# A change to a kernel

A Trainium2 kernel in Tile for eight cores. Each change is traced through the code before it is run; then its result is given, and at the end why.

## The inputs

From the reference program:

~~~python
D_MODEL = 1024
BATCH = 1
SEQ = 512
DEPTH = 1
MIX_WIDTH = D_MODEL
HEAD_DIM = 64
A_WIDTH = D_MODEL // 4
B_WIDTH = D_MODEL // 2
C_WIDTH = D_MODEL // 4
A_HEADS = A_WIDTH // HEAD_DIM
B_HEADS = B_WIDTH // HEAD_DIM
C_GROUPS = C_WIDTH // HEAD_DIM
IN_COLS = 2 * A_WIDTH + 3 * B_WIDTH + 2 * C_WIDTH
CHUNK = 128
MOBA_BLOCK = 256
MOBA_TOPK = 3
Q_BLK = 64
CONV_WIDTH = 31
MEM_LEN = 256
X_HEADS = 4
X_HEAD_DIM = D_MODEL // X_HEADS
D_FF = 4 * D_MODEL
EPS = 1e-6
kernel_name = "hymba_style_gmlp_moba_conformer_hybrid"
_drawn_inputs = setup_float32
def setup_float32(seed: int = 0) -> dict:
    key = jax.random.key(0)
    ks = jax.random.split(key, 24)
    f32 = jnp.float32
    L = DEPTH
    def nrm(k, shape, scale):
        return jax.random.normal(k, shape, f32) * scale
    def gain(k, shape):
        return 1.0 + 0.05 * jax.random.normal(k, shape, f32)
    return {
        "x": nrm(ks[0], (BATCH, SEQ, D_MODEL), 1.0),
        "mem": nrm(ks[1], (BATCH, MEM_LEN, D_MODEL), 1.0),
        "pre_mix_g": gain(ks[2], (L, D_MODEL)),
        "w_in": nrm(ks[3], (L, D_MODEL, IN_COLS), D_MODEL ** -0.5),
        "gate_ln_g": gain(ks[4], (L, A_WIDTH)),
        "gate_ln_b": nrm(ks[5], (L, A_WIDTH), 0.02),
        "w_s": nrm(ks[6], (L, A_HEADS, CHUNK, CHUNK), CHUNK ** -0.5),
        "b_s": nrm(ks[7], (L, A_HEADS, CHUNK), 0.02),
        "w_dw": nrm(ks[8], (L, CONV_WIDTH, C_WIDTH), CONV_WIDTH ** -0.5),
        "b_dw": nrm(ks[9], (L, C_WIDTH), 0.02),
        "conv_gn_g": gain(ks[10], (L, C_WIDTH)),
        "conv_gn_b": nrm(ks[11], (L, C_WIDTH), 0.02),
        "w_out": nrm(ks[12], (L, MIX_WIDTH, D_MODEL), MIX_WIDTH ** -0.5),
        "post_mix_g": gain(ks[13], (L, D_MODEL)),
        "pre_x_g": gain(ks[14], (L, D_MODEL)),
        "mem_g": gain(ks[15], (L, D_MODEL)),
        "w_xq": nrm(ks[16], (L, D_MODEL, D_MODEL), D_MODEL ** -0.5),
        "w_xkv": nrm(ks[17], (L, D_MODEL, 2 * D_MODEL), D_MODEL ** -0.5),
        "w_xo": nrm(ks[18], (L, D_MODEL, D_MODEL), D_MODEL ** -0.5),
        "post_x_g": gain(ks[19], (L, D_MODEL)),
        "pre_ffn_g": gain(ks[20], (L, D_MODEL)),
        "w_ff1": nrm(ks[21], (L, D_MODEL, D_FF), D_MODEL ** -0.5),
        "w_ff2": nrm(ks[22], (L, D_FF, D_MODEL), D_FF ** -0.5),
        "post_ffn_g": gain(ks[23], (L, D_MODEL)),
    }
def setup_float32(seed=0):
    import zlib
    import numpy as np
    out = dict(_drawn_inputs(seed))
    spreads = {}
    factors = {'gate_ln_g': 3.277, 'gate_ln_b': 6.839, 'b_s': 5.301, 'b_dw': 2.715, 'conv_gn_b': 5.599}
    for name, (base, spread) in spreads.items():
        noise = np.random.default_rng([zlib.crc32(name.encode()), seed]).standard_normal(out[name].shape)
        drawn = base * np.exp(spread * noise) if base else spread * noise
        out[name] = __import__('jax').numpy.asarray(drawn.astype(out[name].dtype))
    for name, factor in factors.items():
        out[name] = (out[name] * factor).astype(out[name].dtype)
    return out
def setup_inputs():
    return {k: jnp.asarray(v).astype(jnp.bfloat16) for k, v in setup_float32(0).items()}
~~~

## The kernel

This version passes the check below. Parts that the changes do not touch are left out, as marked.

~~~python
import numpy as np
import ml_dtypes
from concourse import bass, mybir
AXES = ("core_a", "core_b", "hbm")
G8 = [list(range(8))]
NEG = -1.0e30
EPS = 1e-6
def input_shard_spec():
    return {
        "w_ff1": (None, None, AXES),
        "w_ff2": (None, AXES, None),
    }
def _consts():
    bf = ml_dtypes.bfloat16
    i = np.arange(128)
    eye = np.eye(128)
    mask_q = np.where(i[None, :] <= i[:, None], 0.0, NEG)
    mask_k = np.where(i[:, None] <= i[None, :], 0.0, NEG)
    ones = np.ones((128, 128))
    mean = np.full((128, 128), 2.0 ** -10)
    blk64 = (i[:, None] // 64 == i[None, :] // 64) / 64.0
    blk8 = (i[:, None] // 8 == i[None, :] // 8) / 1024.0
    tril = (i[:, None] <= i[None, :]).astype(np.float64)
# ... lines 24 to 34 left out
    perm = np.zeros((8, 128, 128))
# ... lines 36 to 49 left out
def kernel(tc, ins, outs):
    nc = tc.nc
    bf = mybir.dt.bfloat16
    f32 = mybir.dt.float32
    AL = mybir.AluOpType
    AF = mybir.ActivationFunctionType
    ET = mybir.EngineType
    X = mybir.AxisListType.X
    V, S, T, P, Y = nc.vector, nc.scalar, nc.tensor, nc.gpsimd, nc.sync
# ... lines 59 to 68 left out
    def gate(later, earlier):
        tc.add_manual_dep(later.ins, earlier.ins.name,
                          mybir.DependencyInfo(mybir.DependencyClass.Sync, mybir.DependencyReason.DATA), reason="load order")
    with tc.sbuf_pool(name="sb", bufs=1) as sb, tc.sbuf_pool(name="wk", bufs=2) as wk, \
            tc.psum_pool(name="ps", bufs=1) as ps:
        def t(shape, dt, name):
            return sb.tile(shape, dt, name=name)
        def bank(name, shape=None):
            return ps.tile(shape or [128, 512], f32, tag="p", bufs=7, name=name)
        bsa = t([128, 8, 24], f32, "bsa")
# ... lines 79 to 82 left out
        oa = [t([128, 1024], bf, f"oa{c}") for c in range(4)]
        landing = [bsa, yall, kv, *x2a, *part, *oa]
        with tc.manual_schedule(engines={ET.PE, ET.Activation, ET.DVE, ET.SP, ET.Pool}), \
                tc.collective(replica_groups=G8, shared_outs=[b[:] for b in landing], sems=len(landing)) as cc:
            def exchange(dst, dst_ap, src_ap, **kw):
                j = next(n for n, b in enumerate(landing) if b is dst)
                inc = cc.remote_dma_broadcast_einops(dst_ap, src_ap, remote_sem=cc.sems[j], **kw)
                cc.wait_inc(cc.sems[j], inc, acquire=[dst[:]])
# ... lines 91 to 96 left out
            V.memset(warm[:], 0.0)
            V.memset(cvec[:], 0.0)
            V.memset(vecs[:], 0.0)
            S.dma_start(out=ca[:].rearrange("p a b -> p (a b)"), in_=c_ca[:, :])
            for i in (1, 3):
                S.dma_start(out=xt[i][:], in_=x_d[128 * i:128 * i + 128, :])
            S.preload_act_table_set("natural_log_exp_and_others")
            vec0 = t([8, 128], bf, "vec0")
            Y.dma_start(out=xt[0][:], in_=x_d[0:128, :])
# ... lines 106 to 121 left out
            cb = t([128, 8, 128], bf, "cb")
            mask_q, mask_k, mean_m, cen64, blk64, blk8, tril, sel = [cb[:, j, :] for j in range(8)]
            sele = t([128, 32], bf, "sele")
            Y.dma_start(out=cb[:].rearrange("p a b -> p (a b)"), in_=c_cb[:, :])
            for n, name in enumerate(["pre_mix_g", "post_mix_g", "pre_x_g", "mem_g", "post_x_g", "pre_ffn_g", "post_ffn_g"]):
                Y.dma_start(out=vecs[8 * n:8 * n + 8, :], in_=ins[name][0].rearrange("(k p) -> k p", p=128))
            qT = t([128, 512], bf, "qT")
            kT = t([128, 512], bf, "kT")
            Y.dma_start(out=qT[64:128, :], in_=c_qaug[:, :])
            Y.dma_start(out=kT[64:128, :], in_=c_kaug[ds(pid, 1), :, :].rearrange("a p t -> (a p) t"))
            xown = t([64, 1024], bf, "xown")
            Y.dma_start(out=xown[:], in_=x_d[ds(pid * 64, 64), :])
# ... lines 134 to 144 left out
            bs = t([128, 1], bf, "bs")
            P.dma_start(out=bs[:], in_=ins["b_s"][0][ds(qgrp, 1), :].rearrange("a t -> t a"))
            lng = t([128, 32], bf, "lng")
            lnb = t([128, 32], bf, "lnb")
            P.dma_start(out=lng[:], in_=ins["gate_ln_g"][0:1, ds(qid * 32, 32)].broadcast_to([128, 32]))
            P.dma_start(out=lnb[:], in_=ins["gate_ln_b"][0:1, ds(qid * 32, 32)].broadcast_to([128, 32]))
            wm = ps.tile([128, 512], f32, tag="w", bufs=1, name="wm")
            def heat(n):
                for _ in range(n):
                    T.matmul(wm[:], lhsT=warm[:, 0:128], rhs=warm[:], start=True, stop=True)
# ... lines 155 to 162 left out
            def x_stat(i):
                junk = wk.tile([128, 1024], bf, name="junk")
                acc = ss[i // 2][:, i % 2:i % 2 + 1]
                if i % 2 == 0:
                    V.scalar_tensor_tensor(junk[:], xt[i][:], 2.0 ** -10, xt[i][:], op0=AL.mult, op1=AL.mult, accum_out=acc)
                else:
                    S.activation(junk[:], xt[i][:], AF.Square, scale=1.0 / 32, accum_out=acc)
            def x_rstd(j):
                S.activation(ss[j][:], ss[j][:], AF.Ln, bias=EPS)
                S.activation(ss[j][:], ss[j][:], AF.Exp, scale=-0.5)
                for i in range(2):
                    V.tensor_scalar(dgr[2 * j + i][:], eye, ss[j][:, i:i + 1], None, op0=AL.mult)
            tr = {}
            def x_tr(i):
                pa, pb = bank("tr0"), bank("tr1")
                for k in range(8):
                    T.matmul((pa if k < 4 else pb)[:, 128 * (k % 4):128 * (k % 4) + 128], lhsT=xt[i][:, 128 * k:128 * k + 128],
                             rhs=dgr[i][:], start=(k % 4 == 0), stop=(k % 4 == 3), skip_group_check=True)
                tr[i] = pa, pb
            def x_out(i, h, by, ks=range(4)):
                c = slice(128 * i, 128 * i + 128)
                p = tr[i][h]
                if by is S:
                    for k in ks:
                        S.activation(hT[:, 4 * h + k, c], p[:, 128 * k:128 * k + 128], AF.Copy, scale=gmix[:, 4 * h + k:4 * h + k + 1])
                elif by is P:
                    S.activation(hT[:, 4 * h:4 * h + 4, c], p[:].rearrange("p (k t) -> p k t", k=4), AF.Copy)
                    P.tensor_tensor(hT[:, 4 * h:4 * h + 4, c], hT[:, 4 * h:4 * h + 4, c],
                                    gmix[:, 4 * h:4 * h + 4].unsqueeze(2).broadcast_to([128, 4, 128]), op=AL.mult)
                else:
                    lo, n = ks[0], len(ks)
                    by.tensor_tensor(hT[:, 4 * h + lo:4 * h + lo + n, c], p[:, 128 * lo:128 * (lo + n)].rearrange("p (k t) -> p k t", k=n),
                                     gmix[:, 4 * h + lo:4 * h + lo + n].unsqueeze(2).broadcast_to([128, n, 128]), op=AL.mult)
            va = bank("va")
            def va_mm(i):
                for k in range(8):
                    T.matmul(va[:, 128 * i:128 * i + 128], lhsT=hT[:, k, 128 * i:128 * i + 128], rhs=wva[:, k, :],
                             start=(i == 0 and k == 0), stop=(i == 3 and k == 7), skip_group_check=True)
            x_stat(0)
            x_stat(1)
            V.tensor_copy(gmix[:], gp0[:])
            x_rstd(0)
# ... lines 205 to 207 left out
            heat(1)
            x_tr(1)
            x_out(0, 1, P)
            x_out(0, 0, V)
            x_rstd(1)
            S.preload_act_table_set("gelu_and_others")
            heat(2)
            x_out(1, 0, V)
            x_tr(2)
            x_out(1, 1, P)
            x_out(2, 1, S)
            va_mm(0)
            x_tr(3)
            x_out(2, 0, V)
            x_out(3, 0, V)
            x_out(3, 1, V)
            va_mm(1)
            cps = bank("cps", [128, 32])
            T.matmul(cps[:, 0:32], lhsT=cvec[:], rhs=sele[:, 0:32], start=True, stop=True)
            va_mm(2)
            va_mm(3)
            va3 = va[:].rearrange("p (i c) -> p i c", i=4)
            vu = t([128, 4, 64], bf, "vu")
            S.activation(vu[:], va3[:, :, 64:128], AF.Gelu)
            vaug = t([128, 4, 128], bf, "vaug")
            P.memset(vaug[:], 1.0)
            bst = t([128, 4, 6], f32, "bst")
            for i in range(4):
                last_bn = V.bn_stats(bst[:, i, :], vu[:, i, 0:32])
            exchange(bsa, bsa[:], bst[:].rearrange("p a b -> p (a b)"), repeat="R p f -> S p R f")
            V.tensor_copy(vaug[:, :, 0:64], va3[:, :, 0:64])
            wkv = t([128, 8, 256], bf, "wkv")
# ... lines 240 to 248 left out
                rr = slice(4 * h, 4 * h + 4)
                for dst, src in ((wo[0:64, rr], wob[:, rr]), (wo[64:96, rr], woa[:, rr]), (wo[96:128, rr], woc[:, rr])):
                    Y.dma_start(out=dst, in_=src)
            wxq = t([128, 8, 1024], bf, "wxq")
            w_xq = ins["w_xq"][0].rearrange("(k p) c -> p k c", p=128)
            Y.dma_start(out=wxq[:, 0:3], in_=w_xq[:, 0:3])
            ag = bank("ag")
            for k in range(8):
                T.matmul(ag[:], lhsT=wag[:, k, :], rhs=hT[:, k, :], start=(k == 0), stop=(k == 7))
            wcol = t([128, 16], f32, "wcol")
            V.tensor_copy(wcol[:], cps[:, 0:16])
            wcb = t([128, 4], bf, "wcb")
            P.memset(wcb[:], 0.0)
            V.tensor_copy(wcb[0:64, 0:3], cps[0:64, 16:19])
            cw = t([128, 16, 64], bf, "cw")
            P.tensor_tensor(cw[:], perm[:, 0:64].unsqueeze(1).broadcast_to([128, 16, 64]),
                            wcol[:].unsqueeze(2).broadcast_to([128, 16, 64]), op=AL.mult)
            mss = t([128, 2], f32, "mss")
            mjunk = [wk.tile([128, 1024], bf, name="junk") for j in range(2)]
            V.scalar_tensor_tensor(mjunk[1][:], mem[:, 1, :], 2.0 ** -10, mem[:, 1, :], op0=AL.mult, op1=AL.mult, accum_out=mss[:, 1:2])
            S.activation(mjunk[0][:], mem[:, 0, :], AF.Square, scale=1.0 / 32, accum_out=mss[:, 0:1])
            th = t([64, 512], f32, "th")
            S.activation(th[:], ag[64:128, :], AF.Tanh, scale=0.5)
            S.preload_act_table_set("natural_log_exp_and_others")
            qp = [bank("qp", [128, 256]) for h in range(2)]
            for h in range(2):
                for k in range(8):
                    T.matmul(qp[h][:], lhsT=wqk[:, k, :], rhs=hT[:, k, 256 * h:256 * h + 256], start=(k == 0), stop=(k == 7))
            y2 = t([128, 544], bf, "y2")
            P.memset(y2[:], 0.0)
            V.scalar_tensor_tensor(y2[0:64, 32:544], th[:], 1.0, ag[0:64, :], op0=AL.add, op1=AL.mult)
            gps = bank("gps", [128, 64])
            T.matmul(gps[:], lhsT=vecs[:], rhs=eye[:, 0:64], start=True, stop=True)
            cps2 = bank("cps2", [128, 4])
            T.matmul(cps2[:, 0:4], lhsT=perm[:], rhs=wcb[:], start=True, stop=True)
            wps = bank("wps", [128, 128])
            T.matmul(wps[:], lhsT=ws[:], rhs=eye, start=True, stop=True)
            V.tensor_copy(kT[0:64, 0:256], qp[0][64:128, :])
            S.activation(qT[0:64, 0:256], qp[0][0:64, :], AF.Copy)
            V.tensor_copy(y2[64:128, 31:543], y2[0:64, 32:544])
            S.activation(qT[0:64, 256:512], qp[1][0:64, :], AF.Copy)
            V.tensor_copy(kT[0:64, 256:512], qp[1][64:128, :])
            gnc = t([128, 4], f32, "gnc")
            V.tensor_copy(gnc[:], cps2[:, 0:4])
            gc = t([128, 64], f32, "gc")
            S.activation(gc[:], gps[:], AF.Copy)
            g_pm, g_px, g_mem, g_pox, g_pf = [gc[:, 8 * n:8 * n + 8] for n in range(1, 6)]
            yT = t([128, 512], bf, "yT")
            att = {}
            def att_s(i):
                c = slice(128 * i, 128 * i + 128)
                n = 128 * (i + 1)
                sp = bank("sp")
                T.matmul(sp[:, 0:n], lhsT=qT[:, c], rhs=kT[:, 0:n], start=True, stop=False, skip_group_check=True)
                T.matmul(sp[:, c], lhsT=eye, rhs=mask_q, start=False, stop=True, skip_group_check=True)
                mx = wk.tile([128, 1], f32, name="mx")
                V.reduce_max(mx[:], sp[:, 0:n], axis=X)
                dg = wk.tile([128, 128], bf, name="dg")
                V.tensor_scalar(dg[:], eye, mx[:], -1.0, op0=AL.mult, op1=AL.mult)
                att[i] = dg
            def att_t(i):
                c = slice(128 * i, 128 * i + 128)
                n = 128 * (i + 1)
                dg = att[i]
                tp = bank("tp")
                for j in range(i + 1):
                    T.matmul(tp[:, 128 * j:128 * j + 128], lhsT=kT[:, 128 * j:128 * j + 128], rhs=qT[:, c], start=(j == 0), stop=False,
                             skip_group_check=True)
                T.matmul(tp[:, c], lhsT=eye, rhs=mask_k, start=False, stop=False, skip_group_check=True)
                T.matmul(tp[:, 0:n].rearrange("p (j q) -> p j q", q=128), lhsT=ones, rhs=dg[:].unsqueeze(1).broadcast_to([128, i + 1, 128]),
                         start=False, stop=True, skip_group_check=True)
                pT = wk.tile([128, 512], bf, name="pT")
                S.activation(pT[:, 0:n], tp[:, 0:n], AF.Exp, scale=0.125)
                att[i] = pT
            def att_v(i):
                pT = att[i]
                op = bank("op", [128, 128])
                for j in range(i + 1):
                    T.matmul(op[:], lhsT=vaug[:, j, :], rhs=pT[:, 128 * j:128 * j + 128], start=(j == 0), stop=(j == i))
                lr = wk.tile([64, 128], f32, name="lr")
                S.activation(lr[:], op[64:128, :], AF.Ln)
                S.activation(lr[:], lr[:], AF.Exp, scale=-1.0)
                att[i] = op, lr
            def att_o(i):
                c = slice(128 * i, 128 * i + 128)
                op, lr = att[i]
                return V.tensor_tensor(yT[0:64, c], op[0:64, :], lr[:], op=AL.mult)
            cv = bank("cv", [128, 256])
            def conv(lo, hi):
                for m in range(lo, hi):
                    for hf in range(2):
                        T.matmul(cv[64 * hf:64 * hf + 64, :], lhsT=cw[:, m, :], rhs=y2[:, 256 * hf + 2 * m + 2:256 * hf + 2 * m + 258],
                                 start=(m == 0), stop=(m == 15), tile_position=(0, 64 * hf))
            mT = t([128, 8, 256], bf, "mT")
            def mem_tr(j, hk, on_act):
                mp = bank("mp")
                for k in range(4):
                    T.matmul(mp[:, 128 * k:128 * k + 128], lhsT=mem[:, j, 512 * hk + 128 * k:512 * hk + 128 * k + 128], rhs=eye,
                             start=(k == 0), stop=(k == 3), skip_group_check=True)
                dst = mT[:, 4 * hk:4 * hk + 4, 128 * j:128 * j + 128]
                src = mp[:].rearrange("p (k t) -> p k t", k=4)
                if on_act:
                    S.activation(dst, src, AF.Copy)
                else:
                    V.tensor_copy(dst, src)
            def fold_mem(h):
                c = slice(128 * h, 128 * h + 128)
                P.tensor_tensor(wkv[:, :, c], wkv[:, :, c], g_mem.unsqueeze(2).broadcast_to([128, 8, 128]), op=AL.mult)
            att_s(0)
            att_s(1)
            mem_tr(0, 0, True)
            mem_tr(0, 1, True)
            fold_mem(0)
            conv(0, 4)
            att_s(2)
            att_t(0)
            conv(4, 8)
            att_t(1)
            att_s(3)
            mv = t([128, 4, 2], f32, "mv")
            bsa4 = bsa[:].rearrange("p r (i s) -> p i r s", i=4)
            bsr = t([128, 4, 48], f32, "bsr")
            V.tensor_copy(bsr[:].rearrange("p i (r s) -> p i r s", r=8), bsa4)
            for i in range(4):
                V.bn_aggr(mv[:, i, :], bsr[:, i, :])
            conv(8, 16)
            att_t(2)
            c1 = t([128, 256], bf, "c1")
            S.activation(c1[:], cv[:], AF.Identity, bias=gnc[:, 0:1])
            rsa = t([128, 4], f32, "rsa")
            S.activation(rsa[:], mv[:, :, 1], AF.Ln, bias=EPS)
            S.activation(rsa[:], rsa[:], AF.Exp, scale=-0.5)
            att_v(0)
            mu = bank("mu", [128, 256])
            T.matmul(mu[:], lhsT=cen64, rhs=c1[:], start=True, stop=True)
            sqc = t([128, 256], bf, "sqc")
            S.activation(sqc[:], mu[:], AF.Square)
            vl = t([128, 4, 32], f32, "vl")
            V.tensor_tensor(vl[:], vu[:, :, 0:32], mv[:, :, 0:1].broadcast_to([128, 4, 32]), op=AL.subtract)
            V.tensor_tensor(vl[:], vl[:], rsa[:].unsqueeze(2).broadcast_to([128, 4, 32]), op=AL.mult)
            vlb = t([128, 4, 32], bf, "vlb")
            P.tensor_tensor(vl[:], vl[:], lng[:].unsqueeze(1).broadcast_to([128, 4, 32]), op=AL.mult)
            P.tensor_tensor(vlb[:], vl[:], lnb[:].unsqueeze(1).broadcast_to([128, 4, 32]), op=AL.add)
            fold_mem(1)
            wsT = t([128, 128], bf, "wsT")
            V.tensor_tensor(wsT[:], wps[:], tril, op=AL.mult)
            att_t(3)
            att_v(1)
            vr = bank("vr", [128, 256])
            T.matmul(vr[:], lhsT=blk64, rhs=sqc[:], start=True, stop=True)
            att_o(0)
            att_o(1)
            rsc = t([128, 256], f32, "rsc")
            S.activation(rsc[:], vr[:], AF.Ln, bias=EPS)
            S.activation(rsc[:], rsc[:], AF.Exp, scale=-0.5)
            xc = t([128, 256], f32, "xc")
            V.tensor_tensor(xc[:], mu[:], rsc[:], op=AL.mult)
            V.tensor_scalar(xc[:], xc[:], gnc[:, 1:2], gnc[:, 2:3], op0=AL.mult, op1=AL.add)
            zc = t([128, 256], f32, "zc")
            V.tensor_scalar(zc[:], xc[:], -40.0, None, op0=AL.max)
            att_v(2)
            mxp = bank("mxp", [128, 128])
            T.matmul(mxp[:], lhsT=wsT[:], rhs=vlb[:].rearrange("p a b -> p (a b)"), start=True, stop=True)
            ya = t([128, 4, 32], bf, "ya")
            V.scalar_tensor_tensor(ya[:], mxp[:].rearrange("p (a b) -> p a b", a=4), bs[:], vu[:, :, 32:64], op0=AL.add, op1=AL.mult)
            S.activation(zc[:], zc[:], AF.Exp, scale=-1.0)
            S.activation(zc[:], zc[:], AF.Ln, bias=1.0)
            S.activation(zc[:], zc[:], AF.Exp, scale=-1.0)
            att_v(3)
            att_o(2)
            yap = bank("yap", [32, 512])
            for i in range(4):
                T.matmul(yap[:, 128 * i:128 * i + 128], lhsT=ya[:, i, :], rhs=eye, start=(i == 0), stop=(i == 3), skip_group_check=True)
            for hf in range(2):
                V.tensor_tensor(yT[96:128, 256 * hf:256 * hf + 256], xc[64 * hf:64 * hf + 32, :], zc[64 * hf:64 * hf + 32, :], op=AL.mult)
            S.activation(yT[64:96, :], yap[:], AF.Copy)
            last_y = att_o(3)
            exchange(yall, yall[:], yT[:], rearrange="R p (S t) -> S p R t")
            gate(Y.dma_start(out=wxq[:, 3:8], in_=w_xq[:, 3:8]), last_y)
            mem_tr(1, 0, False)
            mem_tr(1, 1, True)
            g1x = t([128, 8], f32, "g1x")
            V.tensor_tensor(g1x[:], g_pm, g_px, op=AL.mult)
            g2f = t([128, 8], f32, "g2f")
            V.tensor_tensor(g2f[:], g_pox, g_pf, op=AL.mult)
            def b8(col, n=64):
                return col.unsqueeze(2).broadcast_to([128, 8, n])
# ... lines 436 to 446 left out
            for j in range(2):
                V.tensor_scalar(dm[:, j, :], eye, mss[:, j:j + 1], None, op0=AL.mult)
            kvs = t([128, 512], bf, "kvs")
            rmb = t([128, 256], f32, "rmb")
            def keys():
                rmp = bank("rmp", [128, 256])
                T.matmul(rmp[:], lhsT=ones, rhs=dm[:].rearrange("p a b -> p (a b)"), start=True, stop=True)
                S.activation(rmb[:], rmp[:], AF.Copy)
                kp = bank("kp", [128, 256])
                for k in range(8):
                    T.matmul(kp[:], lhsT=wkv[:, k, 0:128], rhs=mT[:, k, :], start=(k == 0), stop=(k == 7))
                return kp
            def keys_out(kp):
                V.tensor_tensor(kvs[:, 0:256], kp[:], rmb[:], op=AL.mult)
            def values():
                vp = bank("vp", [128, 256])
                for j in range(2):
                    for k in range(8):
                        T.matmul(vp[:, 128 * j:128 * j + 128], lhsT=mT[:, k, 128 * j:128 * j + 128], rhs=wkv[:, k, 128:256],
                                 start=(j == 0 and k == 0), stop=(j == 1 and k == 7), skip_group_check=True)
                for j in range(2):
                    last = S.activation(kvs[:, 256 + 128 * j:384 + 128 * j], vp[:, 128 * j:128 * j + 128], AF.Copy, scale=mss[:, j:j + 1])
                return last
            def proj(w, rhs, name):
                yps = [bank(name, [128, 4, 64]) for h in range(2)]
                for h in range(2):
                    for r in range(8):
                        for m in range(4):
                            T.matmul(yps[h][:, m, :], lhsT=w[:, r, 512 * h + 128 * m:512 * h + 128 * m + 128], rhs=rhs[r // 4][:, r % 4, :],
                                     start=(r == 0 and m == 0), stop=(r == 7 and m == 3), skip_group_check=True)
                return yps
            def b4(col, h):
                return col[:, 4 * h:4 * h + 4].unsqueeze(2).broadcast_to([128, 4, 64])
            def post_norm(yps, gcomb, xgres, name, done, fill, gpost):
                sq = wk.tile([128, 8, 64], bf, name="sq")
                t1 = [wk.tile([128, 4, 64], bf, name=f"t1{h}") for h in range(2)]
                t2 = wk.tile([128, 8, 64], bf, name="t2")
                for h in range(2):
                    S.activation(sq[:, 4 * h:4 * h + 4], yps[h][:], AF.Square)
                    V.tensor_tensor(t1[h][:], yps[h][:], b4(gcomb, h), op=AL.mult)
                fill(0)
                V.tensor_tensor(t2[:, 0:4], yps[0][:], b4(gpost, 0), op=AL.mult)
                sp_ = bank("ssp", [128, 64])
                for k in range(8):
                    T.matmul(sp_[:], lhsT=mean_m, rhs=sq[:, k, :], start=(k == 0), stop=(k == 7))
                r = wk.tile([128, 64], f32, name="r")
                S.activation(r[:], sp_[:], AF.Ln, bias=EPS)
                rb = wk.tile([128, 64], bf, name="rb")
                S.activation(rb[:], r[:], AF.Exp, scale=-0.5)
                og = [t([128, 4, 64], bf, f"{name}{h}") for h in range(2)]
                for h in range(2):
                    V.tensor_tensor(t1[h][:], t1[h][:], rb[:].unsqueeze(1).broadcast_to([128, 4, 64]), op=AL.mult)
                    made = V.tensor_tensor(og[h][:], t1[h][:], xgres[:, 4 * h:4 * h + 4], op=AL.add)
                    done(og[h], h, made)
                fill(1)
                V.tensor_tensor(t2[:, 4:8], yps[1][:], b4(gpost, 1), op=AL.mult)
                return og, rb, t2
            def plain_norm(t2, rb, xres, name):
                oo = t([128, 8, 64], bf, name)
                V.tensor_tensor(t2[:], t2[:], rb[:].unsqueeze(1).broadcast_to([128, 8, 64]), op=AL.mult)
                V.tensor_tensor(oo[:], t2[:], xres, op=AL.add)
                return oo
            kp = keys()
            keys_out(kp)
            last_kv = values()
            heat(1)
            yp = proj(wo, (yall[:, 0:4], yall[:, 4:8]), "yp")
            x1g, rb1, t2x = post_norm(yp, g1x[:], xg, "x1g", lambda *_: None, lambda n: heat(1), g_pm)
            exchange(kv, kv[:], kvs[:], repeat="R p f -> S p R f")
            wxo = t([128, 8, 1024], bf, "wxo")
            w_xo = ins["w_xo"][0].rearrange("(k p) c -> p k c", p=128)
            for h in range(2):
                gate(Y.dma_start(out=wxo[:, 4 * h:4 * h + 4], in_=w_xo[:, 4 * h:4 * h + 4]), last_kv)
# ... lines 520 to 582 left out
            def send_x2(og, h, made):
                last_x2.append(made)
                exchange(x2a[h], x2a[h][:].rearrange("p r k t -> p r (k t)"), og[:].rearrange("p k t -> p (k t)"),
                         repeat="R p f -> S p R f")
# ... lines 587 to 602 left out
            for c in range(4):
                j2 = wk.tile([128, 128], bf, name="j2")
# ... lines 605 to 621 left out
            for m in range(4):
                rl = wk.tile([128, 512], bf, name="rl")
# ... lines 624 to 626 left out
            f2p, pcs, fins = {}, {}, {}
            def ff2(c, ms):
                if c not in f2p:
                    f2p[c] = [bank("f2p") for nh in range(2)]
                for m in ms:
                    for nh in range(2):
                        T.matmul(f2p[c][nh][:], lhsT=f1[:, m, 128 * c:128 * c + 128], rhs=wf2[:, m, 512 * nh:512 * nh + 512],
                                 start=(m == 0), stop=(m == 3))
            def ff2_out(c):
                pc = wk.tile([128, 1024], bf, name="pc")
                V.tensor_copy(pc[:, 0:512], f2p[c][0][:])
                S.activation(pc[:, 512:1024], f2p[c][1][:], AF.Copy)
                exchange(part[c], part[c][:], pc[:].rearrange("p (g e) -> p g e", g=8), rearrange="R (S t) g e -> S (t g) R e")
            def fin_sum(c):
                fs = bank("fs", [128, 128])
                for r in range(8):
                    T.matmul(fs[:], lhsT=eye, rhs=part[c][:, r, :], start=(r == 0), stop=(r == 7))
                j3 = wk.tile([128, 128], bf, name="j2")
                fss = wk.tile([128, 1], f32, name="fss")
                S.activation(j3[:], fs[:], AF.Square, accum_out=fss[:])
                fsb = wk.tile([128, 1], bf, name="fsb")
                V.tensor_copy(fsb[:], fss[:])
                fg = wk.tile([128, 128], f32, name="fg")
                V.tensor_tensor(fg[:], fs[:], g3[:], op=AL.mult)
                fins[c] = fsb, fg
            def fin(c):
                fsb, fg = fins[c]
                fm = bank("fm", [128, 2])
                T.matmul(fm[:, 0:1], lhsT=blk8, rhs=fsb[:], start=True, stop=True)
                fr = wk.tile([128, 1], f32, name="fr")
                S.activation(fr[:], fm[:, 0:1], AF.Ln, bias=e2[:, c:c + 1])
                S.activation(fr[:], fr[:], AF.Exp, scale=-0.5)
                fo = wk.tile([128, 128], bf, name="fo")
                V.scalar_tensor_tensor(fo[:], fg[:], fr[:], x2f[:, c, :], op0=AL.mult, op1=AL.add)
                exchange(oa[c], oa[c][:].rearrange("p (g e) -> p g e", g=8), fo[:],
                         repeat="R (t g) e -> S (R t) g e", sizes={"t": 16, "g": 8})
            def store(c):
                Y.dma_start(out=outs[0][0].rearrange("(r c t) d -> c r t d", r=8, c=4)[c], in_=oa[c][:])
            for c in range(2):
                ff2(c, range(4))
                ff2_out(c)
            for c in (2, 3):
                ff2(c, (0, 1))
                fin_sum(c - 2)
                ff2(c, (2,))
                fin(c - 2)
                ff2(c, (3,))
                ff2_out(c)
            store(0)
            fin_sum(2)
            fin(2)
            store(1)
            fin_sum(3)
            fin(3)
# ... lines 681 to 683 left out
~~~

## The check

Each version is built for the chip and then run in the instruction-level simulator with its race detector on. The run must end, and the outputs must be finite and agree with the reference within bounds. A version can fail by a data race, a semaphore race, a deadlock, NaN or inf, wrong values, a read of memory that it has not written, or a refusal by the build. The simulator fills memory that was never written with NaN and refuses most reads of bytes that still belong to an earlier tile. Tile gives a tile its slot at its first write; tiles of one tag take their slots in the order in which the code first writes them, while other ready work may be reordered; a deadlock over slots is found when the kernel is built.

## Change 1, to the kernel above

~~~diff
--- before.py
+++ after.py
@@ -97,6 +97,12 @@
             V.memset(warm[:], 0.0)
             V.memset(cvec[:], 0.0)
             V.memset(vecs[:], 0.0)
+            y2 = t([128, 544], bf, "y2")
+            V.memset(y2[:], 0.0)
+            vaug = t([128, 4, 128], bf, "vaug")
+            V.memset(vaug[:], 1.0)
+            wcb = t([128, 4], bf, "wcb")
+            V.memset(wcb[:], 0.0)
             S.dma_start(out=ca[:].rearrange("p a b -> p (a b)"), in_=c_ca[:, :])
             for i in (1, 3):
                 S.dma_start(out=xt[i][:], in_=x_d[128 * i:128 * i + 128, :])
@@ -123,8 +129,6 @@
             mask_q, mask_k, mean_m, cen64, blk64, blk8, tril, sel = [cb[:, j, :] for j in range(8)]
             sele = t([128, 32], bf, "sele")
             Y.dma_start(out=cb[:].rearrange("p a b -> p (a b)"), in_=c_cb[:, :])
-            for n, name in enumerate(["pre_mix_g", "post_mix_g", "pre_x_g", "mem_g", "post_x_g", "pre_ffn_g", "post_ffn_g"]):
-                Y.dma_start(out=vecs[8 * n:8 * n + 8, :], in_=ins[name][0].rearrange("(k p) -> k p", p=128))
             qT = t([128, 512], bf, "qT")
             kT = t([128, 512], bf, "kT")
             Y.dma_start(out=qT[64:128, :], in_=c_qaug[:, :])
@@ -147,6 +151,8 @@
             lng = t([128, 32], bf, "lng")
             lnb = t([128, 32], bf, "lnb")
             P.dma_start(out=lng[:], in_=ins["gate_ln_g"][0:1, ds(qid * 32, 32)].broadcast_to([128, 32]))
+            vecm = t([8, 128], bf, "vecm")
+            P.dma_start(out=vecm[:], in_=ins["mem_g"][0].rearrange("(k p) -> k p", p=128))
             P.dma_start(out=lnb[:], in_=ins["gate_ln_b"][0:1, ds(qid * 32, 32)].broadcast_to([128, 32]))
             wm = ps.tile([128, 512], f32, tag="w", bufs=1, name="wm")
             def heat(n):
@@ -198,6 +204,15 @@
                 for k in range(8):
                     T.matmul(va[:, 128 * i:128 * i + 128], lhsT=hT[:, k, 128 * i:128 * i + 128], rhs=wva[:, k, :],
                              start=(i == 0 and k == 0), stop=(i == 3 and k == 7), skip_group_check=True)
+            ag = [bank("ag", [128, 256]) for h in range(2)]
+            th = t([64, 2, 256], f32, "th")
+            def ag_mm(h):
+                for k in range(8):
+                    T.matmul(ag[h][:], lhsT=wag[:, k, :], rhs=hT[:, k, 256 * h:256 * h + 256], start=(k == 0), stop=(k == 7))
+            def gated(h):
+                c = 256 * h
+                V.scalar_tensor_tensor(y2[0:64, 32 + c:288 + c], th[:, h, :], 1.0, ag[h][0:64, :], op0=AL.add, op1=AL.mult)
+                V.tensor_copy(y2[64:128, 31 + c:287 + c], y2[0:64, 32 + c:288 + c])
             x_stat(0)
             x_stat(1)
             V.tensor_copy(gmix[:], gp0[:])
@@ -210,27 +225,36 @@
             x_out(0, 1, P)
             x_out(0, 0, V)
             x_rstd(1)
-            S.preload_act_table_set("gelu_and_others")
+            x_out(1, 1, P)
             heat(2)
             x_out(1, 0, V)
             x_tr(2)
-            x_out(1, 1, P)
             x_out(2, 1, S)
+            x_out(2, 0, V)
+            x_tr(3)
+            x_out(3, 0, V)
+            x_out(3, 1, V, range(0, 2))
+            x_out(3, 1, S, range(2, 4))
+            S.preload_act_table_set("gelu_and_others")
             va_mm(0)
-            x_tr(3)
-            x_out(2, 0, V)
-            x_out(3, 0, V)
-            x_out(3, 1, V)
-            va_mm(1)
             cps = bank("cps", [128, 32])
             T.matmul(cps[:, 0:32], lhsT=cvec[:], rhs=sele[:, 0:32], start=True, stop=True)
+            wcol = t([128, 16], f32, "wcol")
+            V.tensor_copy(wcol[:], cps[:, 0:16])
+            V.tensor_copy(wcb[0:64, 0:3], cps[0:64, 16:19])
+            cw = t([128, 16, 64], bf, "cw")
+            P.tensor_tensor(cw[:], perm[:, 0:64].unsqueeze(1).broadcast_to([128, 16, 64]),
+                            wcol[:].unsqueeze(2).broadcast_to([128, 16, 64]), op=AL.mult)
+            va_mm(1)
+            ag_mm(0)
             va_mm(2)
             va_mm(3)
             va3 = va[:].rearrange("p (i c) -> p i c", i=4)
+            S.activation(th[:, 0, :], ag[0][64:128, :], AF.Tanh, scale=0.5)
             vu = t([128, 4, 64], bf, "vu")
             S.activation(vu[:], va3[:, :, 64:128], AF.Gelu)
-            vaug = t([128, 4, 128], bf, "vaug")
-            P.memset(vaug[:], 1.0)
+            gated(0)
+            ag_mm(1)
             bst = t([128, 4, 6], f32, "bst")
             for i in range(4):
                 last_bn = V.bn_stats(bst[:, i, :], vu[:, i, 0:32])
@@ -249,50 +273,32 @@
                 rr = slice(4 * h, 4 * h + 4)
                 for dst, src in ((wo[0:64, rr], wob[:, rr]), (wo[64:96, rr], woa[:, rr]), (wo[96:128, rr], woc[:, rr])):
                     Y.dma_start(out=dst, in_=src)
+            for n, name in enumerate(["pre_mix_g", "post_mix_g", "pre_x_g", "mem_g", "post_x_g", "pre_ffn_g", "post_ffn_g"]):
+                Y.dma_start(out=vecs[8 * n:8 * n + 8, :], in_=ins[name][0].rearrange("(k p) -> k p", p=128))
             wxq = t([128, 8, 1024], bf, "wxq")
             w_xq = ins["w_xq"][0].rearrange("(k p) c -> p k c", p=128)
-            Y.dma_start(out=wxq[:, 0:3], in_=w_xq[:, 0:3])
-            ag = bank("ag")
-            for k in range(8):
-                T.matmul(ag[:], lhsT=wag[:, k, :], rhs=hT[:, k, :], start=(k == 0), stop=(k == 7))
-            wcol = t([128, 16], f32, "wcol")
-            V.tensor_copy(wcol[:], cps[:, 0:16])
-            wcb = t([128, 4], bf, "wcb")
-            P.memset(wcb[:], 0.0)
-            V.tensor_copy(wcb[0:64, 0:3], cps[0:64, 16:19])
-            cw = t([128, 16, 64], bf, "cw")
-            P.tensor_tensor(cw[:], perm[:, 0:64].unsqueeze(1).broadcast_to([128, 16, 64]),
-                            wcol[:].unsqueeze(2).broadcast_to([128, 16, 64]), op=AL.mult)
-            mss = t([128, 2], f32, "mss")
-            mjunk = [wk.tile([128, 1024], bf, name="junk") for j in range(2)]
-            V.scalar_tensor_tensor(mjunk[1][:], mem[:, 1, :], 2.0 ** -10, mem[:, 1, :], op0=AL.mult, op1=AL.mult, accum_out=mss[:, 1:2])
-            S.activation(mjunk[0][:], mem[:, 0, :], AF.Square, scale=1.0 / 32, accum_out=mss[:, 0:1])
-            th = t([64, 512], f32, "th")
-            S.activation(th[:], ag[64:128, :], AF.Tanh, scale=0.5)
+            Y.dma_start(out=wxq[:, 0:2], in_=w_xq[:, 0:2])
+            S.activation(th[:, 1, :], ag[1][64:128, :], AF.Tanh, scale=0.5)
             S.preload_act_table_set("natural_log_exp_and_others")
             qp = [bank("qp", [128, 256]) for h in range(2)]
             for h in range(2):
                 for k in range(8):
                     T.matmul(qp[h][:], lhsT=wqk[:, k, :], rhs=hT[:, k, 256 * h:256 * h + 256], start=(k == 0), stop=(k == 7))
-            y2 = t([128, 544], bf, "y2")
-            P.memset(y2[:], 0.0)
-            V.scalar_tensor_tensor(y2[0:64, 32:544], th[:], 1.0, ag[0:64, :], op0=AL.add, op1=AL.mult)
-            gps = bank("gps", [128, 64])
-            T.matmul(gps[:], lhsT=vecs[:], rhs=eye[:, 0:64], start=True, stop=True)
+            gated(1)
+            gps0 = bank("gps0", [128, 8])
+            T.matmul(gps0[:], lhsT=vecm[:], rhs=eye[0:8, 0:8], start=True, stop=True)
+            g_mem = t([128, 8], f32, "g_mem")
+            V.tensor_copy(g_mem[:], gps0[:])
             cps2 = bank("cps2", [128, 4])
             T.matmul(cps2[:, 0:4], lhsT=perm[:], rhs=wcb[:], start=True, stop=True)
             wps = bank("wps", [128, 128])
             T.matmul(wps[:], lhsT=ws[:], rhs=eye, start=True, stop=True)
             V.tensor_copy(kT[0:64, 0:256], qp[0][64:128, :])
             S.activation(qT[0:64, 0:256], qp[0][0:64, :], AF.Copy)
-            V.tensor_copy(y2[64:128, 31:543], y2[0:64, 32:544])
-            S.activation(qT[0:64, 256:512], qp[1][0:64, :], AF.Copy)
-            V.tensor_copy(kT[0:64, 256:512], qp[1][64:128, :])
             gnc = t([128, 4], f32, "gnc")
             V.tensor_copy(gnc[:], cps2[:, 0:4])
-            gc = t([128, 64], f32, "gc")
-            S.activation(gc[:], gps[:], AF.Copy)
-            g_pm, g_px, g_mem, g_pox, g_pf = [gc[:, 8 * n:8 * n + 8] for n in range(1, 6)]
+            V.tensor_copy(kT[0:64, 256:512], qp[1][64:128, :])
+            S.activation(qT[0:64, 256:512], qp[1][0:64, :], AF.Copy)
             yT = t([128, 512], bf, "yT")
             att = {}
             def att_s(i):
@@ -353,59 +359,52 @@
                     V.tensor_copy(dst, src)
             def fold_mem(h):
                 c = slice(128 * h, 128 * h + 128)
-                P.tensor_tensor(wkv[:, :, c], wkv[:, :, c], g_mem.unsqueeze(2).broadcast_to([128, 8, 128]), op=AL.mult)
-            att_s(0)
-            att_s(1)
-            mem_tr(0, 0, True)
-            mem_tr(0, 1, True)
+                P.tensor_tensor(wkv[:, :, c], wkv[:, :, c], g_mem[:].unsqueeze(2).broadcast_to([128, 8, 128]), op=AL.mult)
             fold_mem(0)
-            conv(0, 4)
-            att_s(2)
+            conv(0, 8)
+            for i in range(4):
+                att_s(i)
+                if i == 1:
+                    mv = t([128, 4, 2], f32, "mv")
+                    bsa4 = bsa[:].rearrange("p r (i s) -> p i r s", i=4)
+                    bsr = t([128, 4, 48], f32, "bsr")
+                    V.tensor_copy(bsr[:].rearrange("p i (r s) -> p i r s", r=8), bsa4)
+                    for n in range(4):
+                        V.bn_aggr(mv[:, n, :], bsr[:, n, :])
+                    rsa = t([128, 4], f32, "rsa")
+                    S.activation(rsa[:], mv[:, :, 1], AF.Ln, bias=EPS)
+                    S.activation(rsa[:], rsa[:], AF.Exp, scale=-0.5)
+            conv(8, 16)
             att_t(0)
-            conv(4, 8)
             att_t(1)
-            att_s(3)
-            mv = t([128, 4, 2], f32, "mv")
-            bsa4 = bsa[:].rearrange("p r (i s) -> p i r s", i=4)
-            bsr = t([128, 4, 48], f32, "bsr")
-            V.tensor_copy(bsr[:].rearrange("p i (r s) -> p i r s", r=8), bsa4)
-            for i in range(4):
-                V.bn_aggr(mv[:, i, :], bsr[:, i, :])
-            conv(8, 16)
-            att_t(2)
             c1 = t([128, 256], bf, "c1")
             S.activation(c1[:], cv[:], AF.Identity, bias=gnc[:, 0:1])
-            rsa = t([128, 4], f32, "rsa")
-            S.activation(rsa[:], mv[:, :, 1], AF.Ln, bias=EPS)
-            S.activation(rsa[:], rsa[:], AF.Exp, scale=-0.5)
-            att_v(0)
-            mu = bank("mu", [128, 256])
-            T.matmul(mu[:], lhsT=cen64, rhs=c1[:], start=True, stop=True)
-            sqc = t([128, 256], bf, "sqc")
-            S.activation(sqc[:], mu[:], AF.Square)
             vl = t([128, 4, 32], f32, "vl")
             V.tensor_tensor(vl[:], vu[:, :, 0:32], mv[:, :, 0:1].broadcast_to([128, 4, 32]), op=AL.subtract)
             V.tensor_tensor(vl[:], vl[:], rsa[:].unsqueeze(2).broadcast_to([128, 4, 32]), op=AL.mult)
             vlb = t([128, 4, 32], bf, "vlb")
             P.tensor_tensor(vl[:], vl[:], lng[:].unsqueeze(1).broadcast_to([128, 4, 32]), op=AL.mult)
             P.tensor_tensor(vlb[:], vl[:], lnb[:].unsqueeze(1).broadcast_to([128, 4, 32]), op=AL.add)
-            fold_mem(1)
             wsT = t([128, 128], bf, "wsT")
             V.tensor_tensor(wsT[:], wps[:], tril, op=AL.mult)
+            att_t(2)
+            mu = bank("mu", [128, 256])
+            T.matmul(mu[:], lhsT=cen64, rhs=c1[:], start=True, stop=True)
+            sqc = t([128, 256], bf, "sqc")
+            S.activation(sqc[:], mu[:], AF.Square)
             att_t(3)
-            att_v(1)
+            fold_mem(1)
             vr = bank("vr", [128, 256])
             T.matmul(vr[:], lhsT=blk64, rhs=sqc[:], start=True, stop=True)
-            att_o(0)
-            att_o(1)
             rsc = t([128, 256], f32, "rsc")
             S.activation(rsc[:], vr[:], AF.Ln, bias=EPS)
             S.activation(rsc[:], rsc[:], AF.Exp, scale=-0.5)
             xc = t([128, 256], f32, "xc")
-            V.tensor_tensor(xc[:], mu[:], rsc[:], op=AL.mult)
-            V.tensor_scalar(xc[:], xc[:], gnc[:, 1:2], gnc[:, 2:3], op0=AL.mult, op1=AL.add)
+            V.scalar_tensor_tensor(xc[:], mu[:], gnc[:, 1:2], rsc[:], op0=AL.mult, op1=AL.mult)
             zc = t([128, 256], f32, "zc")
-            V.tensor_scalar(zc[:], xc[:], -40.0, None, op0=AL.max)
+            V.tensor_scalar(zc[:], xc[:], gnc[:, 2:3], -40.0, op0=AL.add, op1=AL.max)
+            att_v(0)
+            att_v(1)
             att_v(2)
             mxp = bank("mxp", [128, 128])
             T.matmul(mxp[:], lhsT=wsT[:], rhs=vlb[:].rearrange("p a b -> p (a b)"), start=True, stop=True)
@@ -414,19 +413,33 @@
             S.activation(zc[:], zc[:], AF.Exp, scale=-1.0)
             S.activation(zc[:], zc[:], AF.Ln, bias=1.0)
             S.activation(zc[:], zc[:], AF.Exp, scale=-1.0)
-            att_v(3)
+            att_o(0)
+            att_o(1)
             att_o(2)
             yap = bank("yap", [32, 512])
             for i in range(4):
                 T.matmul(yap[:, 128 * i:128 * i + 128], lhsT=ya[:, i, :], rhs=eye, start=(i == 0), stop=(i == 3), skip_group_check=True)
+            att_v(3)
             for hf in range(2):
-                V.tensor_tensor(yT[96:128, 256 * hf:256 * hf + 256], xc[64 * hf:64 * hf + 32, :], zc[64 * hf:64 * hf + 32, :], op=AL.mult)
+                V.scalar_tensor_tensor(yT[96:128, 256 * hf:256 * hf + 256], xc[64 * hf:64 * hf + 32, :], gnc[64 * hf:64 * hf + 32, 2:3],
+                                       zc[64 * hf:64 * hf + 32, :], op0=AL.add, op1=AL.mult)
             S.activation(yT[64:96, :], yap[:], AF.Copy)
+            mem_tr(0, 0, True)
             last_y = att_o(3)
             exchange(yall, yall[:], yT[:], rearrange="R p (S t) -> S p R t")
-            gate(Y.dma_start(out=wxq[:, 3:8], in_=w_xq[:, 3:8]), last_y)
-            mem_tr(1, 0, False)
-            mem_tr(1, 1, True)
+            gate(Y.dma_start(out=wxq[:, 2:8], in_=w_xq[:, 2:8]), last_y)
+            mem_tr(0, 1, False)
+            mem_tr(1, 0, True)
+            mem_tr(1, 1, False)
+            mss = t([128, 2], f32, "mss")
+            mjunk = [wk.tile([128, 1024], bf, name="junk") for j in range(2)]
+            V.scalar_tensor_tensor(mjunk[1][:], mem[:, 1, :], 2.0 ** -10, mem[:, 1, :], op0=AL.mult, op1=AL.mult, accum_out=mss[:, 1:2])
+            S.activation(mjunk[0][:], mem[:, 0, :], AF.Square, scale=1.0 / 32, accum_out=mss[:, 0:1])
+            gps = bank("gps", [128, 64])
+            T.matmul(gps[:], lhsT=vecs[:], rhs=eye[:, 0:64], start=True, stop=True)
+            gc = t([128, 64], f32, "gc")
+            V.tensor_copy(gc[:], gps[:])
+            g_pm, g_px, _, g_pox, g_pf = [gc[:, 8 * n:8 * n + 8] for n in range(1, 6)]
             g1x = t([128, 8], f32, "g1x")
             V.tensor_tensor(g1x[:], g_pm, g_px, op=AL.mult)
             g2f = t([128, 8], f32, "g2f")
@@ -448,25 +461,20 @@
                 V.tensor_scalar(dm[:, j, :], eye, mss[:, j:j + 1], None, op0=AL.mult)
             kvs = t([128, 512], bf, "kvs")
             rmb = t([128, 256], f32, "rmb")
-            def keys():
-                rmp = bank("rmp", [128, 256])
-                T.matmul(rmp[:], lhsT=ones, rhs=dm[:].rearrange("p a b -> p (a b)"), start=True, stop=True)
-                S.activation(rmb[:], rmp[:], AF.Copy)
-                kp = bank("kp", [128, 256])
-                for k in range(8):
-                    T.matmul(kp[:], lhsT=wkv[:, k, 0:128], rhs=mT[:, k, :], start=(k == 0), stop=(k == 7))
-                return kp
-            def keys_out(kp):
-                V.tensor_tensor(kvs[:, 0:256], kp[:], rmb[:], op=AL.mult)
+            kp = bank("kp", [128, 256])
+            for k in range(8):
+                T.matmul(kp[:], lhsT=wkv[:, k, 0:128], rhs=mT[:, k, :], start=(k == 0), stop=(k == 7))
+            rmp = bank("rmp", [128, 256])
+            T.matmul(rmp[:], lhsT=ones, rhs=dm[:].rearrange("p a b -> p (a b)"), start=True, stop=True)
+            S.activation(rmb[:], rmp[:], AF.Copy)
+            V.tensor_tensor(kvs[:, 0:256], kp[:], rmb[:], op=AL.mult)
             def values():
                 vp = bank("vp", [128, 256])
                 for j in range(2):
                     for k in range(8):
                         T.matmul(vp[:, 128 * j:128 * j + 128], lhsT=mT[:, k, 128 * j:128 * j + 128], rhs=wkv[:, k, 128:256],
                                  start=(j == 0 and k == 0), stop=(j == 1 and k == 7), skip_group_check=True)
-                for j in range(2):
-                    last = S.activation(kvs[:, 256 + 128 * j:384 + 128 * j], vp[:, 128 * j:128 * j + 128], AF.Copy, scale=mss[:, j:j + 1])
-                return last
+                return vp
             def proj(w, rhs, name):
                 yps = [bank(name, [128, 4, 64]) for h in range(2)]
                 for h in range(2):
@@ -506,12 +514,11 @@
                 V.tensor_tensor(t2[:], t2[:], rb[:].unsqueeze(1).broadcast_to([128, 8, 64]), op=AL.mult)
                 V.tensor_tensor(oo[:], t2[:], xres, op=AL.add)
                 return oo
-            kp = keys()
-            keys_out(kp)
-            last_kv = values()
-            heat(1)
             yp = proj(wo, (yall[:, 0:4], yall[:, 4:8]), "yp")
-            x1g, rb1, t2x = post_norm(yp, g1x[:], xg, "x1g", lambda *_: None, lambda n: heat(1), g_pm)
+            vps = []
+            x1g, rb1, t2x = post_norm(yp, g1x[:], xg, "x1g", lambda *_: None, lambda n: vps.append(values()) if n == 1 else heat(2), g_pm)
+            for j in range(2):
+                last_kv = S.activation(kvs[:, 256 + 128 * j:384 + 128 * j], vps[0][:, 128 * j:128 * j + 128], AF.Copy, scale=mss[:, j:j + 1])
             exchange(kv, kv[:], kvs[:], repeat="R p f -> S p R f")
             wxo = t([128, 8, 1024], bf, "wxo")
             w_xo = ins["w_xo"][0].rearrange("(k p) c -> p k c", p=128)
@@ -635,8 +642,9 @@
             def ff2_out(c):
                 pc = wk.tile([128, 1024], bf, name="pc")
                 V.tensor_copy(pc[:, 0:512], f2p[c][0][:])
-                S.activation(pc[:, 512:1024], f2p[c][1][:], AF.Copy)
+                last = S.activation(pc[:, 512:1024], f2p[c][1][:], AF.Copy)
                 exchange(part[c], part[c][:], pc[:].rearrange("p (g e) -> p g e", g=8), rearrange="R (S t) g e -> S (t g) R e")
+                return last
             def fin_sum(c):
                 fs = bank("fs", [128, 128])
                 for r in range(8):
@@ -661,18 +669,19 @@
                 exchange(oa[c], oa[c][:].rearrange("p (g e) -> p g e", g=8), fo[:],
                          repeat="R (t g) e -> S (R t) g e", sizes={"t": 16, "g": 8})
             def store(c):
-                Y.dma_start(out=outs[0][0].rearrange("(r c t) d -> c r t d", r=8, c=4)[c], in_=oa[c][:])
-            for c in range(2):
+                return Y.dma_start(out=outs[0][0].rearrange("(r c t) d -> c r t d", r=8, c=4)[c], in_=oa[c][:])
+            for c in range(3):
                 ff2(c, range(4))
                 ff2_out(c)
-            for c in (2, 3):
-                ff2(c, (0, 1))
-                fin_sum(c - 2)
-                ff2(c, (2,))
-                fin(c - 2)
-                ff2(c, (3,))
-                ff2_out(c)
-            store(0)
+            ff2(3, (0,))
+            fin_sum(0)
+            ff2(3, (1,))
+            fin(0)
+            ff2(3, (2, 3))
+            last_pc = ff2_out(3)
+            fin_sum(1)
+            fin(1)
+            gate(store(0), last_pc)
             fin_sum(2)
             fin(2)
             store(1)
~~~

### Trace

1. The diff, hunk by hunk.
 - Memsets of `y2`, `vaug`, `wcb` move from P to early V.
 - The seven `vecs` loads move later on Y. A new `vecm` [8,128] is loaded on P.
 - `ag` becomes two [128,256] banks, `th` becomes [64,2,256], and `ag_mm` and `gated` are added.
 - `x_out` calls are reordered; `x_out(3, 1)` is split between V and S. `wcol`, `cw` and the `wcb` copy move up.
 - `g_mem` comes from bank `gps0`; `gps`/`gc` and `mss` move behind the `yall` exchange. The `wxq` split becomes 2/6.
 - All four `att_s` run before any `att_t`, and all four `att_t` run before any `att_v`; the `bsa` aggregation moves into the `att_s` loop. Tags: `sp`, `tp`, `op` under "p", plus `dg`, `pT`, `lr` in `wk`.
 - The `xc`/`zc` algebra, the `mem_tr` placement, keys and `values` are regrouped.
 - The tail runs three `ff2` chunks first, and `store(0)` is gated.

2. Early memsets. Who writes the bytes before the first reads? `V.memset(y2[:], 0.0)`, `vaug` to 1.0 and `wcb` to 0.0 all precede the partial writes in code, and Tile orders those overlapping writes. `vaug[:, :, 64:128]` stays 1.0 for the denominator. This closes.

3. `vecs` and `vecm`. `gps` now comes after the moved loads, and `V.memset(vecs[:], 0.0)` still covers rows 56 to 127. `gps0` has lhsT [8,128] and rhs `eye[0:8, 0:8]`, so K=8, M=128 and N=8, starting at partition 0 on both sides: a legal matmul. `g_mem` is written before `fold_mem(0)`. The hidden lines might read `vecs`, but no printed line does so before the loads.

4. `ag` halves. For h=0, `y2[0:64, 32:288]` and `y2[64:128, 31:287]` are written; for h=1, 288:544 and 287:543. The union equals the old ranges. `th[:, h, :]` is 64x256 and each matmul output is 1 KiB, inside one bank. Each Tanh precedes its `gated` in code. This closes.

5. Split `x_out(3, 1)`. V with `range(0, 2)` gives lo=0, n=2, columns 0:256. S with `range(2, 4)` covers k=2 and 3. Together they cover all four k. ScalarE and VectorE reading one bank at once is a collision by the Trainium skill's PSUM page, but under Tile same-bank pairs on two engines are serialized. This closes.

6. Banks of tag "p", 7 slots, with `wm` in the eighth. The four `x_tr` make eight tiles, and the eighth needs only the readers of `tr[0]`, which stand earlier. Next come `va`, `cps`, `ag` x2, `qp` x2, `gps0`, `cps2`, `wps`. At `wps`, the tiles without a finished reader are at most `qp` x2, `gps0`, `cps2` and `wps`. Then `cv` and four `sp`: `wps`, `cv`, `sp0` to `sp3` are 6, and `tp0` fits. Slots come from a free pool, so a held `wps` blocks nobody.

7. `dg`, 2 slots. Does `att_s(2)` hang? On V, dg2 waits for the last read of dg0, in `att_t(0)` on T. T reaches that through `att_s(2)`, `att_s(3)`, `conv(8, 16)`, whose inputs `qT`, `kT`, `cw`, `y2` come from instructions before dg2; no T instruction on the way needs dg2 or later V work. `att_t(0)` reads dg0, so dg2 is freed. dg3 waits for `att_t(1)` likewise, which reads dg1 and needs a bank: `wps`, `cv`, `sp3`, `tp0`, `tp1` are 5 held. The circle does not form.

8. `pT`, also `wk` with `bufs=2`: `pT = wk.tile([128, 512], bf, name="pT")`. `att_t(0)` fills slot A and `att_t(1)` fills slot B. The only reader of pT0 is `T.matmul(op[:], lhsT=vaug[:, j, :], rhs=pT[...])` in `att_v(0)`. `att_t(2)` on S writes pT2, so this Exp waits until `att_v(0)` has run on T.
 Before the change, T had `att_t(2)` and then directly `att_v(0)`, with pT0 ready; pT3 was followed directly by `att_v(1)`. Both drained.

9. The new order after `att_t(1)`, by engine:
 - S: c1, Exp of pT2, `S.activation(sqc[:], mu[:], AF.Square)`, Exp of pT3, the two `rsc` activations, then `att_v(0)`'s Ln.
 - T: `att_t(2)`, `mu`, `att_t(3)`, `T.matmul(vr[:], lhsT=blk64, rhs=sqc[:], ...)`, then `att_v(0)`.
 Does T reach `att_v(0)`? c1 stands before pT2, so `mu` runs; `att_t(3)` needs dg3, freed in step 7. `vr` needs `sqc`, which stands behind pT2 on S. pT2 waits for `att_v(0)`, which stands behind `vr` on T. The circle is pT2 → `att_v(0)` → `vr` → `sqc` → pT2.

10. Could reordering break it? `op` of `att_v(0)` and `vr` share tag "p", so `op` cannot take its first write before `vr`. Only hoisting `sqc` over pT2 on S would help. The kernel runs under `tc.manual_schedule(engines={ET.PE, ET.Activation, ET.DVE, ET.SP, ET.Pool})`, which names all five engines, S included, and so reads as code order kept on each. The printed lines do not show that call's internals, so this is the one remaining doubt. More banks would not help: the short resource is `pT`.

11. `lr`, 2 slots. lr2 on S waits for `att_o(0)` on V; V has `ya` first, which needs `mxp` on T, itself behind only the `att_v(2)` matmul. `att_o(0)` needs lr0 only. This would drain if it were reached.

12. Algebra. `xc` = mu·g·rsc, `zc` = max(xc+b, -40), and the last product is (xc+b)·sigmoid: the same value. `gnc[64 * hf:64 * hf + 32, 2:3]`, `xc` and `zc` start in the same quadrant. `mem_tr` covers all four (j, hk) before `kp`.

13. Tail and values. `fill(1)` appends `values()` once, `vps[0]` exists before the S copies, and `fold_mem(1)` precedes it. In `ff2`, three chunks hold at most 6 banks, and `ff2_out` frees them without later work; a third `pc` waits only for the first send. `gate(store(0), last_pc)` points back to an earlier instruction. No circle here.

14. Weighing. Data ranges, operands and values close. The one fault is the circle of step 9, independent of timing when S keeps code order, and it is over slots, so it would be met when the kernel is built. The forecast is a deadlock on `pT`; a pass would need the scheduler to hoist `sqc`.

Verdict before the run: it deadlocks (chance of passing: 14 in 100).

### Result

The version deadlocked.

~~~text
concourse.bass_interp.DeadlockException: Deadlock detected!
Tile pT_517 (needed by I-518, InstActivation from kernel.py::327) is waiting for a slot of tag 'pT' (without tag= or offset=, a tile's tag is its name) of pool 'wk' (bufs=2); all of that tag's slots are held by pT_492, pT_499.
If the tiles on a line above must be live at the same time, raise bufs= for their tag or give some of them another tag.
Core 0, ins I-522, InstActivation from kernel.py::394 deadlocked waiting for instruction I-518, InstActivation from kernel.py::327 to start in instruction I-522
Core 0, ins I-531, InstActivation from kernel.py::327 deadlocked waiting for instruction I-522, InstActivation from kernel.py::394 to start in instruction I-531
Core 0, ins I-531, InstActivation from kernel.py::327 deadlocked waiting for instruction I-518, InstActivation from kernel.py::327 to start in instruction I-531
Core 0, ins I-534, InstMatmult from kernel.py::398 deadlocked waiting for instruction I-522, InstActivation from kernel.py::394 to complete in instruction I-534
Core 0, ins I-536, InstActivation from kernel.py::400 deadlocked waiting for instruction I-534, InstMatmult from kernel.py::398 to complete in instruction I-536
Core 0, ins I-536, InstActivation from kernel.py::400 deadlocked waiting for instruction I-531, InstActivation from kernel.py::327 to start in instruction I-536
Core 0, ins I-537, InstActivation from kernel.py::401 deadlocked waiting for instruction I-536, InstActivation from kernel.py::400 to complete in instruction I-537
Core 0, ins I-539, InstTensorScalarPtr from kernel.py::403 deadlocked waiting for instruction I-522, InstActivation from kernel.py::394 to complete in instruction I-539
Core 0, ins I-539, InstTensorScalarPtr from kernel.py::403 deadlocked waiting for instruction I-537, InstActivation from kernel.py::401 to complete in instruction I-539
Core 0, ins I-541, InstTensorScalarPtr from kernel.py::405 deadlocked waiting for 
~~~

## Trying a fix

Step 9's circle: I-518 is `att_t(2)`'s Exp, whose `pT_517` lacks a slot while `pT_492` and `pT_499` hold both; I-522 is the `sqc` Square and I-534 the `vr` matmul. All four `att_t` precede `att_v(0)`, so `pT` needs four slots to keep that order.

~~~diff
--- before.py
+++ after.py
@@ -324,5 +324,5 @@
                 T.matmul(tp[:, 0:n].rearrange("p (j q) -> p j q", q=128), lhsT=ones, rhs=dg[:].unsqueeze(1).broadcast_to([128, i + 1, 128]),
                          start=False, stop=True, skip_group_check=True)
-                pT = wk.tile([128, 512], bf, name="pT")
+                pT = wk.tile([128, 512], bf, name="pT", tag="pT", bufs=4)
                 S.activation(pT[:, 0:n], tp[:, 0:n], AF.Exp, scale=0.125)
                 att[i] = pT
~~~

Four `pT` tiles get four slots, so no Exp waits for `att_v(0)`. The cost is two more slots of 1 KiB per partition; the printed tiles leave ample room. `lr` keeps two: lr2 needs `att_o(0)`, which follows `ya` and `mxp`, and neither needs lr2. At most about six banks are held there. The left-out lines and the long reordering remain the risk, but the data steps of the trace hold. Chance of passing: 84 in 100.

The patched version passed the check.

The pass confirms that `pT` was the short tag and that `dg` and `lr` drain with two slots each. The patch cures the fault for the check and was not run on a chip. The cause's "`pT` needs four slots" is false: read from the code, three would drain, as `att_v(0)` waits for `sqc`, not for the Exp of `att_t(3)`. The patch gives up 2 KiB per partition and no part of the change.

## Why change 1 failed

The deciding rule, from the section on the check and from the message, is that a tile takes its slot at its first write and must wait while all slots of its tag are held.

In the first kernel TensorE ran `att_v(0)` right after `att_t(2)`, and `att_v(1)` came right after `att_t(3)`, so two slots were enough.

On a chip. The build stops while the instructions are being ordered, so no program exists and nothing reaches a chip.

The trace in hindsight. The forecast of the trace was right. Steps 8 and 9 decided it, and both hold.

Step 10 left one doubt, whether ScalarE keeps code order under `manual_schedule`, because that call's internals are not printed. The message settles it for this pair, since the Square of `sqc` waits for the Exp of `att_t(2)` to start. That `att_v(0)` stands behind `vr` is read from the code.

Steps 7 and 11 found that `dg` and `lr` would drain. The patched version leaves both at two slots and passes, which bears them out.

To carry over. When a reorder makes more tiles of one tag before their first reader runs, count them against `bufs`. Then check whether that reader stands, on its in-order queue, behind work that needs the engine now waiting for the slot.
